# A change to a kernel

A Trainium2 kernel in Tile. Each change is traced through the code before it is run; then its result is given, and at the end why.

## The inputs

From the reference program:

~~~python
D_MODEL = 1024
BATCH = 1
SEQ = 1024
DEPTH = 1
GRID_W = 64
D_MIX = D_MODEL
D_CONV = D_MIX // 2
D_ATTN = D_MIX - D_CONV
HEAD_DIM = 64
N_HEADS = D_ATTN // HEAD_DIM
CONV_WIDTH = 31
NA_ROWS = 8
NA_COLS = 16
D_FF = -(-8 * D_MODEL // (3 * 256)) * 256
D_IN = 2 * D_CONV + 3 * D_ATTN
EPS = 1e-6
kernel_name = "hybrid_conformer_conv_neighbourhood_attn_block"
_drawn_inputs = setup_inputs
def setup_inputs(seed: int = 0) -> dict:
    key = jax.random.key(seed)
    ks = jax.random.split(key, 16)
    f32 = jnp.float32
    n = lambda k, shape, s: (jax.random.normal(k, shape, f32) * s).astype(f32)
    return {
        "x": n(ks[0], (BATCH, SEQ, D_MODEL), 1.0),
        "norm1_g": 1.0 + n(ks[1], (DEPTH, D_MODEL), 0.02),
        "w_in": n(ks[2], (DEPTH, D_MODEL, D_IN), D_MODEL ** -0.5),
        "q_norm_g": 1.0 + n(ks[3], (DEPTH, HEAD_DIM), 0.02),
        "k_norm_g": 1.0 + n(ks[4], (DEPTH, HEAD_DIM), 0.02),
        "rpb": n(ks[5], (DEPTH, N_HEADS, 2 * NA_ROWS - 1, 2 * NA_COLS - 1), 0.1),
        "dw_kernel": n(ks[6], (DEPTH, CONV_WIDTH, D_CONV), CONV_WIDTH ** -0.5),
        "dw_bias": n(ks[7], (DEPTH, D_CONV), 0.02),
        "conv_ln_g": 1.0 + n(ks[8], (DEPTH, D_CONV), 0.02),
        "conv_ln_b": n(ks[9], (DEPTH, D_CONV), 0.02),
        "w_out": n(ks[10], (DEPTH, D_MIX, D_MODEL), D_MIX ** -0.5),
        "norm2_g": 1.0 + n(ks[11], (DEPTH, D_MODEL), 0.02),
        "w_gate": n(ks[12], (DEPTH, D_MODEL, D_FF), D_MODEL ** -0.5),
        "w_up": n(ks[13], (DEPTH, D_MODEL, D_FF), D_MODEL ** -0.5),
        "w_down": n(ks[14], (DEPTH, D_FF, D_MODEL), D_FF ** -0.5),
    }
def setup_inputs(seed=0):
    import zlib
    import numpy as np
    out = dict(_drawn_inputs(seed))
    spreads = {}
    factors = {'norm1_g': 5.151,
     'q_norm_g': 8.0,
     'k_norm_g': 8.0,
     'rpb': 5.783,
     'dw_bias': 11.391,
     'conv_ln_g': 19.796,
     'conv_ln_b': 19.197,
     'norm2_g': 4.093}
    for name, (base, spread) in spreads.items():
        noise = np.random.default_rng([zlib.crc32(name.encode()), seed]).standard_normal(out[name].shape)
        drawn = base * np.exp(spread * noise) if base else spread * noise
        out[name] = __import__('jax').numpy.asarray(drawn.astype(out[name].dtype))
    for name, factor in factors.items():
        out[name] = (out[name] * factor).astype(out[name].dtype)
    return out
~~~

## The kernel

This version passes the check below. Parts that the changes do not touch are left out, as marked.

~~~python
import numpy as np
import concourse.bass as bass
import concourse.tile as tile
from concourse import bacc, bass_utils, mybir
F32 = mybir.dt.float32
F32R = mybir.dt.float32r
AF = mybir.ActivationFunctionType
OP = mybir.AluOpType
PSUM = bass.MemoryType.PSUM
P = 128
D = 1024
S = 1024
KB = D // P
DC = 512
NH = 8
HD = 64
CW = 31
FF = 2816
FB = FF // P
EPS = 1e-6
NEG = -1e30
GW = 64
AR = 12
SIDE = ((16, 17, 18, 19, 20, 21, 22),) * 2 + ((16, 17, 18, 19, 20, 21, 22, 23, 24),) + (tuple(range(16, 28)),)
WIN = ((0, 24, 8), (8, 32, 0), (24, 32, 0), (40, 24, 0))
def layout(v):
    f = {k: np.asarray(a)[0] for k, a in v.items()}
    w_in = f["w_in"]
    ag = w_in[:, :2 * DC].reshape(KB, P, 8, P).transpose(2, 1, 0, 3)
    qkv = w_in[:, 2 * DC:].reshape(4, 2, P, 3, 512).transpose(3, 0, 2, 1, 4)
    gu = np.stack([f["w_gate"], f["w_up"]]).reshape(2, KB, P, FB, P).transpose(3, 0, 2, 1, 4)
    order = [m + h * FB // 2 for m in range(FB // 2) for h in range(2)]
    gs = gu[order[:4]].reshape(4, 2, P, 2, 512)
    wq = f["w_out"].reshape(2, 2, 2, P, 2, 512)[::-1].transpose(0, 4, 1, 3, 2, 5)
    w4 = np.stack([np.concatenate([wq[k, d].ravel(), gs[:, d, :, k].ravel()]) for k in range(2) for d in range(2)])
    wd = f["w_down"].reshape(FB, P, D)
    par = np.concatenate([
        f["norm1_g"].reshape(KB, P).T,
        f["dw_kernel"].reshape(CW, 4, P).transpose(2, 1, 0).reshape(P, 4 * CW),
        f["dw_bias"].reshape(4, P).T,
        f["conv_ln_g"].reshape(4, P).T,
        f["conv_ln_b"].reshape(4, P).T,
        np.concatenate([f["q_norm_g"]] * 2)[:, None],
        np.concatenate([f["k_norm_g"]] * 2)[:, None],
    ], axis=1)
    out = {
        "x": f["x"],
        "xt": f["x"].T.reshape(4, 2, P, 2, 512).transpose(3, 0, 2, 1, 4),
        "ag": ag.reshape(8, P, KB * P),
        "qkv": qkv.reshape(3, 4, P, 1024),
        "w4": w4.reshape(4, 256, 2048),
        "gu": gu.reshape(FB, 2, P, KB * P),
        "wd": wd,
        "g2": f["norm2_g"][None],
        "rpb": f["rpb"],
        "par": par,
    }
    return {k: np.ascontiguousarray(a) for k, a in out.items()}
def body(tc, a):
    from contextlib import ExitStack
    with ExitStack() as ctx:
        build(ctx, tc, a)
def build(ctx, tc, a):
    nc = tc.nc
    pe, act, dve, pool = nc.tensor, nc.scalar, nc.vector, nc.gpsimd
    sb = ctx.enter_context(tc.tile_pool(name="sb", bufs=1))
    ps = ctx.enter_context(tc.tile_pool(name="ps", bufs=1, space=PSUM))
    ctx.enter_context(tc.manual_schedule())
    dr = ctx.enter_context(tc.tile_pool(name="dr", bufs=1, space=bass.MemoryType.DRAM))
    def T(tag, shape, bufs, name, dt=F32):
        return sb.tile(shape, dt, tag=tag, bufs=bufs, name=name)
    def G(name, dt=F32):
        return T("G", [P, 1024], 22, name, dt)
    def R(name):
        return T("R", [P, 1024], 3, name)
    def H(name, dt=F32):
        return T("H", [P, 4096], 6, name, dt)
    def ST(name, dt=F32):
        return T("st", [P, 512], 5, name, dt)
    def SM(name, n=8):
        return T("sm", [P, 8], 16, name)[:, :n]
    def lr(w):
        return w[:, :512], w[:, 512:]
    def mm(name):
        return ps.tile([P, 512], F32, tag="mm", bufs=4, name=name)
    def tp(name):
        return ps.tile([P, 512], F32, tag="tp", bufs=2, name=name)
    def cv(name):
        return ps.tile([P, 1024], F32, tag="cv", bufs=1, name=name)
    def split(hi, lo, src, sub=(pool,)):
        act.copy(hi, src)
        n = src.shape[-1] // len(sub)
        for i, eng in enumerate(sub):
            sl = slice(i * n, (i + 1) * n)
            eng.tensor_tensor(*[w[..., sl] for w in (lo, src, hi.bitcast(F32))], OP.subtract)
    def mac(acc, l, r, start, stop):
        (lh, ll), (rh, rl) = l, r
        pe.matmul(acc, lh, rh, start=start, stop=False, skip_group_check=True)
        pe.matmul(acc, lh, rl, start=False, stop=False, skip_group_check=True)
        pe.matmul(acc, ll, rh, start=False, stop=stop, skip_group_check=True)
    woven = []
    def weave():
        if woven:
            woven.pop(0)()
    def unravel():
        while woven:
            weave()
    chunks, raws = [], {}
    pos = [0, 0]
    def want(src, name, dst, sub=(pool,)):
        chunks.append((src, name, dst, sub))
    def issue():
        if pos[0] < len(chunks):
            src, name, _, _ = chunks[pos[0]]
            raws[pos[0]] = R(name + "r")
            d = raws[pos[0]]
            if len(src.shape) == 3:
                d = d.rearrange("p (k m) -> p k m", k=src.shape[1])
            nc.sync.dma_start(d, src)
            pos[0] += 1
    def take(n=1, ahead=True):
        for _ in range(n):
            i = pos[1]
            while pos[0] <= i:
                issue()
            _, _, dst, sub = chunks[i]
            hi, lo = dst()
            split(hi, lo, raws.pop(i), sub)
            pos[1] += 1
            if ahead and pos[0] < i + 4:
                issue()
    def take_parts(jobs, n=4, sub=pool):
        i = pos[1]
        hi, lo = chunks[i][2]()
        w = 1024 // n
        def part(o):
            sl = slice(o, o + w)
            split(hi[:, sl], lo[:, sl], raws[i][:, sl], (sub,))
            if o + w == 1024:
                raws.pop(i)
                issue()
        pos[1] += 1
        jobs.extend(lambda o=o: part(o) for o in range(0, 1024, w))
    def g_pair(name, into):
        def dst():
            hl = (G(name + "h", F32R), G(name + "l", F32R))
            into.append(hl)
            return hl
        return dst
    wn = {n: [] for n in range(3)}
    wag = {(i, c): [] for i in range(2) for c in range(4)}
    for k2 in range(4):
        want(a["qkv"][1, k2], f"wk{k2}", g_pair(f"wk{k2}", wn[1]), (dve, pool))
    for c in range(4):
        for i in (1, 0):
            want(a["ag"][4 * i + c], f"ag{i}{c}", g_pair(f"ag{i}{c}", wag[i, c]))
    for n in (0, 2):
        for k2 in range(4):
            want(a["qkv"][n, k2], f"w{n}{k2}", g_pair(f"w{n}{k2}", wn[n]))
    BLK = {"B11": 0, "B12": 1, "B21": 2, "B22": 3}
    pw = {n: dr.tile([256, 2048], F32, name=n) for n in ("P1", "P2", "P3", "P4")}
    wq = {}
    def block(n):
        return a["w4"][BLK[n]] if n in BLK else pw[n]
    def sum_steps():
        def copy(n, m):
            return lambda: nc.sync.dma_start(pw[n], block(m))
        def add(n, m):
            return lambda: pool.dma_start(pw[n], block(m), accum_op=OP.add, max_dma_last_dim=2048)
        return [[copy("P1", "B12"), copy("P3", "B12")], [], [add("P1", "B11"), add("P3", "B22")], [],
                [copy("P2", "P1")], [], [add("P2", "B22")], [], [copy("P4", "P2")], [], [add("P4", "B21")]]
    def wq_dst(n, j):
        def dst():
            if j == 0:
                wq[n] = H(f"w{n}", F32R)
            return [wq[n][:, o + j * 1024:o + j * 1024 + 1024] for o in (0, 2048)]
        return dst
    for n in ("B11", "P3", "P4", "P2", "P1", "B21", "B22"):
        for j in range(2):
            want(block(n)[64 * j:64 * j + 64].rearrange("r (h e) -> (r h) e", h=2), f"{n}{j}", wq_dst(n, j))
    hT = [[H(f"hT{h}{w}", F32R).rearrange("p (k s) -> p k s", s=512) for w in range(2)] for h in range(2)]
    x_t, xr = {}, {}
    FIRST, SECOND, ALL = slice(0, 256), slice(256, 512), slice(0, 512)
    def load_x(t):
        x_t[t] = G(f"x{t}")
        nc.sync.dma_start(x_t[t], a["x"][t * P:(t + 1) * P, :])
    def load_xt(h, kp, sl):
        if (h, kp) not in xr:
            xr[h, kp] = G(f"xt{h}{kp}").rearrange("p (k s) -> p k s", s=512)
        nc.sync.dma_start(xr[h, kp][:, :, sl], a["xt"][h, kp][:, :, sl])
    for kp in range(4):
        load_xt(0, kp, FIRST)
# ... lines 193 to 196 left out
    par = T("par", [P, 146], 1, "par")
# ... lines 198 to 202 left out
    eps = T("eps", [P, 1], 1, "eps")
    dve.memset(eps, EPS)
    warm = SM("warm", 1)
# ... lines 206 to 211 left out
    t1 = [dr.tile([NH, 16, 15, ncol], F32, name=f"t1{ty}") for ty, ncol in enumerate((24, 32, 24))]
    tf = {(rh, ty): dr.tile([8, 16, NH, AR * t1[ty].shape[-1]], F32, name=f"tf{rh}{ty}")
          for rh in range(2) for ty in range(3)}
    def rstd_of(ss, scale, name):
        n = ss.shape[-1]
        sd = SM(name + "d", n)
        act.activation(sd, ss, AF.Sqrt, bias=eps, scale=scale)
        r = SM(name + "r", n)
        dve.reciprocal(r, sd)
        return r
    r1 = T("r1", [P, 8], 1, "r1")
    def h_split(h, k, sl):
        src = xr[h, k // 2][:, k % 2, sl]
        hi, lo = [w[:, k, sl] for w in hT[h]]
        act.activation(hi, src, AF.Copy, scale=g1[:, k:k + 1])
        dve.scalar_tensor_tensor(lo, src, g1[:, k:k + 1], hi.bitcast(F32), OP.mult, OP.subtract)
    def bn_sum(t, ss=None):
        st, mv = T("bn", [P, 2, 6], 2, f"sb{t}"), SM(f"sv{t}", 2)
        ss = SM(f"s1{t}", 1) if ss is None else ss
        for i in range(2):
            dve.bn_stats(st[:, i], x_t[t][:, i * 512:(i + 1) * 512])
        dve.bn_aggr(mv, st)
        dve.scalar_tensor_tensor(ss, mv[:, 0:1], mv[:, 0:1], mv[:, 1:2], OP.mult, OP.add)
        return ss, 1.0
    def sq_sum(t):
        ss = SM(f"s1{t}", 1)
        act.activation(cv(f"j{t}"), x_t[t], AF.Square, accum_out=ss)
        return ss, 1.0 / D
    def stats1(t):
        ss, scale = (bn_sum if t % 2 else sq_sum)(t)
        sd = SM(f"sd1{t}", 1)
        act.activation(sd, ss, AF.Sqrt, bias=eps, scale=scale)
        dve.reciprocal(r1[:, t:t + 1], sd)
    rb = []
    def r_rows(h):
        if not rb:
            rb.append(G("rb"))
        pt = tp(f"rb{h}")
        for i in range(4):
            pe.transpose(pt[:, i * P:(i + 1) * P], r1[:, 4 * h + i:4 * h + i + 1].to_broadcast([P, P]), ident)
        dve.tensor_copy(rb[0][:, h * 512:(h + 1) * 512], pt)
    def nat(n, t):
        z = mm(f"z{n}{t}")
        h, o = divmod(t * P, 512)
        for k in range(KB):
            mac(z, [q[:, k, o:o + P] for q in hT[h]],
                [q[:, (k % 2) * 512:(k % 2) * 512 + 512] for q in wn[n][k // 2]], k == 0, k == KB - 1)
            weave()
        return z
    u = []
    def span(t):
        lo, hi = max(0, 15 - t), min(S, S + 15 - t)
        return slice(lo, hi), slice(lo + t - 15, hi + t - 15)
# ... lines 265 to 302 left out
    def side():
        next(sides, None)
    conv = conv_taps()
    def pump(n):
        for _ in range(n):
            if not next(conv, False):
                return
    qT, kT = H("qT").rearrange("p (c s) -> p c s", s=S), H("kT").rearrange("p (c s) -> p c s", s=S)
    def head_sq(n, t, z):
# ... lines 312 to 322 left out
        sd = SM(f"d{n}{t}")
        act.activation(sd, ss, AF.Sqrt, bias=eps, scale=1.0 / HD)
        return sd
    def head_scale(n, t, z, sd):
        r = SM(f"r{n}{t}")
        dve.reciprocal(r, sd)
        dve.tensor_scalar(r, r, r1[:, t:t + 1], None, op0=OP.mult)
        zn = ST(f"zn{n}{t}")
        dve.tensor_tensor(zn.rearrange("p (h d) -> p h d", d=HD), z.rearrange("p (h d) -> p h d", d=HD),
                          r[:, :, None].to_broadcast([P, NH, HD]), OP.mult)
        return zn
    def head_T(n, t, zn):
        pt = tp(f"zt{n}{t}")
        for c in range(4):
            pe.transpose(pt[:, c * P:(c + 1) * P], zn[:, c * P:(c + 1) * P], ident)
        if n == 0:
            q5 = qT.rearrange("p c (h b i j) -> p c h b i j", h=2, b=4, j=16)
            p5 = pt.rearrange("p (c i b j) -> p c i b j", c=4, i=2, j=16)
            for i in range(2):
                act.activation(q5[:, :, t // 4, :, 2 * (t % 4) + i, :], p5[:, :, i], AF.Copy, scale=qgs)
        else:
            act.activation(kT[:, :, t * P:(t + 1) * P], pt.rearrange("p (c s) -> p c s", s=P), AF.Copy, scale=kg)
    vd = dr.tile([S, 512], F32, name="vd")
    def value_out(t, z):
        vs = ST(f"vs{t}")
        act.activation(vs, z, AF.Copy, scale=r1[:, t:t + 1])
        nc.scalar.dma_start(vd[t * P:(t + 1) * P, :], vs)
    pend = []
    def step(post=None, n_taps=4):
        todo = pend[:]
        pend.clear()
        if post is not None:
            pend.append(post)
        behind()
        for f in todo:
            f(n_taps)
        if not todo:
            pump(n_taps)
        side()
    def head_post(n, t, z):
        def f(n_taps):
            sd = head_sq(n, t, z)
            pump(1 if n == 0 else 2)
            zn = head_scale(n, t, z, sd)
            pump(1)
            woven.extend([lambda: None] * 7)
            woven.append(lambda: head_T(n, t, zn))
            if n == 0:
                side()
        return f
    def glu_step(c, h, part, accs, extra=None):
        acc = accs[part] = mm(f"gl{c}{h}{part}")
        w = [q.rearrange("p (k m) -> p k m", m=P) for q in wag[1 - part, c][0]]
        for k in range(KB):
            mac(acc, [q[:, k, :] for q in w], [q[:, k, :] for q in hT[h]], k == 0, k == KB - 1)
            weave()
        if extra:
            extra(0)
        def gate(n_taps):
            sg = accs["sg"] = ST(f"sg{c}{h}")
            row = rb[0][:, h * 512:(h + 1) * 512]
            dve.tensor_tensor(sg, acc, row, OP.mult)
            act.activation(sg, sg, AF.Sigmoid)
            dve.tensor_tensor(sg, sg, row, OP.mult)
            pump(n_taps - 1)
        def val(n_taps):
            if h == 0:
                u.append([G(f"u{c}"), False])
            dve.tensor_tensor(u[c][0][:, h * 512:(h + 1) * 512], acc, accs["sg"], OP.mult)
            u[c][1] = h == 1
            pump(3)
        step((gate, val)[part])
# ... lines 395 to 398 left out
        def fill1(ty):
            n = 15 * t1[ty].shape[-1]
            nc.sync.dma_start(t1[ty].rearrange("h j u b -> (h j) (u b)"), neg[:, :n])
        def fill2(rh, ty):
            n = 3 * AR * t1[ty].shape[-1] if ty != 1 else 2 * AR * 32
            for o in range(0, NH * AR * t1[ty].shape[-1], n):
                w = min(n, NH * AR * t1[ty].shape[-1] - o)
                nc.sync.dma_start(tf[rh, ty].rearrange("i j h c -> (i j) (h c)")[:, o:o + w], neg[:, :w])
        def run(ty, j):
            b0, shift = ((max(j - 8, 0), 15), (j, 7), (min(j, 8), 7))[ty]
            o = b0 - j + shift
            nc.sync.dma_start(t1[ty][:, j, :, b0:b0 + 16], a["rpb"][:, :, o:o + 16])
        def rows_of(rh, ty, i):
            ncol = t1[ty].shape[-1]
            a0 = max(i - 4, 0) if rh == 0 else min(i, 4)
            u0 = a0 - i + (7 if rh == 0 else 3)
            nc.sync.dma_start(tf[rh, ty][i, :, :, a0 * ncol:(a0 + 8) * ncol],
                              t1[ty][:, :, u0:u0 + 8, :].rearrange("h j u b -> j h (u b)"))
# ... lines 417 to 425 left out
    def behind(n=6):
        for _ in range(n):
            if aside_dma:
                aside_dma.pop(0)()
    def project(n, t, post):
        z = nat(n, t)
        step(post(n, t, z))
    zs = [mm(f"z1{t}") for t in range(2)]
    for kp in range(4):
        parts = []
# ... lines 436 to 456 left out
    pend.extend(head_post(1, t, zs[t]) for t in range(2))
# ... lines 458 to 477 left out
    act.activation(ss, ss, AF.Sqrt, bias=eps)
# ... lines 479 to 483 left out
    for t in range(4, 8):
        project(1, t, head_post)
        if t in (4, 6):
            take()
        if t == 4:
            bias_tables()
    for c in range(1, 4):
        for h in range(2):
            accs = {}
            for part in range(2):
                glu_step(c, h, part, accs)
                if c < 3 and part == 0 or c == 3 and (h, part) != (1, 1):
                    take(2 if c == 3 and h == part == 0 else 1)
    steps = sum_steps()
    def aside_sum():
        for f in steps.pop(0) if steps else ():
            f()
    for t in range(8):
        project(0, t, head_post)
        aside_sum()
        if t % 2 == 0:
            take()
    def table(rh, ty):
        n = AR * t1[ty].shape[-1]
        src = tf[rh, ty].rearrange("i j h c -> (i j) (h c)")
        if rh == 0 and ty == 0:
            parts = [(G(f"tab{k}")[:, :n * min(3, NH - 3 * k)], 3 * k) for k in range(3)]
        else:
            parts = [(H(f"tab{rh}{ty}")[:, :NH * n], 0)]
        heads = []
        for w, h0 in parts:
            nc.sync.dma_start(w, src[:, h0 * n:h0 * n + w.shape[-1]])
            heads += [w[:, o:o + n] for o in range(0, w.shape[-1], n)]
        return heads
    vwt, vw = {}, {}
    def load_vw(cb, g):
        c0, ncol, _ = WIN[cb]
        if g % 2 == 0:
            vwt[cb, g // 2] = G(f"vw{cb}{g}").rearrange("p (g d) -> p g d", d=512)
        vw[cb, g] = vwt[cb, g // 2][:4 * ncol, g % 2, :]
        nc.sync.dma_start(vw[cb, g], vd.rearrange("(r c) d -> r c d", c=GW)[g * 4:g * 4 + 4, c0:c0 + ncol, :])
    k4 = kT.rearrange("p c (r w) -> p c r w", w=GW)
    order = [(rh, cb) for cb in (0, 3, 1, 2) for rh in range(2)]
    tab, es, pTs, os_, at, sums, pp = {}, {}, {}, {}, {}, {}, {}
    def score_mm(i):
        s_, hp = divmod(i, 4)
        rh, cb = order[s_]
        t = rh * 4 + cb
        c0, ncol, _ = WIN[cb]
        out = []
        for hh in range(2):
            s = mm(f"s{i}{hh}")[:, :AR * ncol]
            pe.matmul(s, qT[hh * HD:(hh + 1) * HD, hp, t * P:(t + 1) * P],
                      k4[hh * HD:(hh + 1) * HD, hp, rh * 4:rh * 4 + AR, c0:c0 + ncol], start=True, stop=True)
            out.append(s)
        return out
    def score_exp(i, ss):
        s_, hp = divmod(i, 4)
        rh, cb = order[s_]
        n = AR * WIN[cb][1]
        e = es[i] = G(f"e{i}").rearrange("p (h n) -> p h n", h=2)[:, :, :n]
        rs = SM(f"rs{i}", 2)
        for hh in range(2):
            mx = SM(f"mx{i}{hh}", 1)
            dve.tensor_tensor_reduce(out=e[:, hh], in0=ss[hh], in1=tab[rh, cb][2 * hp + hh], scale=-1.0,
                                     scalar=3.0e38, op0=OP.add, op1=OP.min, accum_out=mx)
            act.activation(e[:, hh], e[:, hh], AF.Exp, bias=mx, scale=-1.0, accum_out=rs[:, hh:hh + 1])
        sums[i] = rs
    def score_norm(i):
        rs = sums.pop(i)
        dve.reciprocal(rs, rs)
        for hh in range(2):
            pool.tensor_scalar(es[i][:, hh], es[i][:, hh], rs[:, hh:hh + 1], 1.0, op0=OP.mult, op1=OP.mult)
    def flip(i):
        s_, hp = divmod(i, 4)
        m = 4 * WIN[order[s_][1]][1]
        pp[i] = cv(f"p{i}")
        for hh in range(2):
            pt = pp[i][:, hh * 512:hh * 512 + 384]
            for g in range(3):
                pe.transpose(pt[:m, g * P:(g + 1) * P], es[i][:, hh, g * m:(g + 1) * m], ident)
        pTs[i] = G(f"pT{i}").rearrange("p (n h q) -> p n h q", h=2, q=P)[:m, :3]
    def flip_out(i, hh):
        m = pTs[i].shape[0]
        (dve.tensor_copy, act.copy)[hh](pTs[i][:, :, hh], pp[i][:m, hh * 512:hh * 512 + 384].rearrange(
            "p (n q) -> p n q", q=P))
    def weigh(i):
        s_, hp = divmod(i, 4)
        rh, cb = order[s_]
        if hp == 0:
            os_[s_] = tp(f"o{s_}").rearrange("p (c q) -> p c q", c=4)
        for g in range(3):
            for hh in range(2):
                c = (2 * hp + hh) * HD
                pe.matmul(os_[s_][hh * HD:(hh + 1) * HD, hp], vw[cb, rh + g][:, c:c + HD], pTs[i][:, g, hh],
                          start=g == 0, stop=g == 2)
    rowf, diff, a11 = [], [], {}
    def evac_hi(s_):
        rh, cb = order[s_]
        if rh == 0:
            if not rowf:
                rowf.extend(G(f"rf{j}").rearrange("p (c b q) -> p c b q", c=2, b=4) for j in range(2))
            for j in range(2):
                act.copy(rowf[j][:, :, cb], os_[s_][:, 2 * j:2 * j + 2])
        else:
            a11[cb] = [w.rearrange("p (c q) -> p c q", c=4) for w in lr(G(f"a11{cb}", F32R))]
            act.copy(a11[cb][0], os_[s_])
    def evac_lo(s_, js=(0, 1)):
        rh, cb = order[s_]
        if rh == 0:
            return
        if not diff:
            diff.extend(G(f"df{j}").rearrange("p (c b q) -> p c b q", c=2, b=4) for j in range(2))
        for j in js:
            cs = slice(2 * j, 2 * j + 2)
            hi, lo = [w[:, cs] for w in a11[cb]]
            dve.tensor_tensor(lo, os_[s_][:, cs], hi.bitcast(F32), OP.subtract)
            dve.tensor_tensor(diff[j][:, :, cb], os_[s_][:, cs], rowf[j][:, :, cb], OP.subtract)
    def value(t):
        aside_sum()
        z = nat(2, t)
        step(lambda n_taps: (value_out(t, z), pump(n_taps)))
    jobs = []
    def load_window(cb):
        for g in range(4):
            load_vw(cb, g)
    for t in range(6):
        value(t)
        if t == 2:
            while aside_dma:
                behind()
            tab[0, 0] = table(0, 0)
# ... lines 616 to 620 left out
    s0 = score_mm(0)
# ... lines 622 to 625 left out
    s1 = score_mm(1)
# ... lines 627 to 633 left out
    xd = dr.tile([S, D], F32, name="xd")
    x2, xn, qop = {}, {}, {}
    def lhs(p, c, cb):
        if p == "n1":
            return [w[:, c] for w in a11[cb]]
        q, o = qop[LHS[p]], c * 512 + cb * P
        return [q[:, o:o + P], q[:, 2048 + o:2048 + o + P]]
    LHS = {"n7": "Q3", "n4": "A22", "n6": "Q2", "n5": "Q1", "n2": "A12", "n3": "Q4"}
    RHS = {"n1": "B11", "n7": "P3", "n4": "P4", "n6": "P2", "n5": "P1", "n2": "B21", "n3": "B22"}
    CB = (0, 3, 1, 2)
    def proj(p, cb, acc, cs=range(4), start=True):
        w = wq[RHS[p]]
        for c in cs:
            mac(acc, lhs(p, c, cb), [w[:, o + c * 512:o + c * 512 + 512] for o in (0, 2048)],
                start and c == 0, c == 3)
            weave()
    def q_split(n, f, j, eng):
        if j == 0:
            qop[n] = H(n, F32R)
        split(*[qop[n][:, o + j * 1024:o + j * 1024 + 1024] for o in (0, 2048)],
              f[j].rearrange("p c b q -> p (c b q)"), (eng,))
    wide = []
    def four(name):
        n = len(wide)
        wide.append(lr(cv(name)) if n % 4 == 0 else wide[n - 1] if n % 4 == 1 else None)
        return wide[n][n % 4] if n % 4 < 2 else tp(name)
    def conv_T(t):
        y = four(f"y{t}")
        for c in range(4):
            pe.transpose(y[:, c * P:(c + 1) * P], u[c][0][:, t * P:(t + 1) * P], ident)
        return y
    cs = {}
    def conv_stats(t, y):
        st6, mv, sd = SM(f"bs{t}", 6), SM(f"bm{t}", 2), SM(f"bd{t}", 1)
        dve.bn_stats(st6, y)
        dve.bn_aggr(mv, st6)
        act.activation(sd, mv[:, 1:2], AF.Sqrt, bias=eps)
        cs[t] = y, mv, sd
        if 1 <= t <= 4:
            conv_scale(t - 1)
        if t >= 4:
            conv_scale(t)
    def conv_scale(t):
        y, mv, sd = cs.pop(t)
        r = SM(f"br{t}", 1)
        dve.reciprocal(r, sd)
        if t % 2 == 0:
            xx = G(f"xh{t}")
            xh.extend([xx[:, :512], xx[:, 512:]])
        if t >= 6:
            dve.tensor_scalar(xh[t], y, mv[:, 0:1], r, op0=OP.subtract, op1=OP.mult)
        else:
            nb = SM(f"bb{t}", 1)
            dve.scalar_tensor_tensor(nb, mv[:, 0:1], -1.0, r, OP.mult, OP.mult)
            act.activation(xh[t], y, AF.Identity, bias=nb, scale=r)
    def conv_silu(h, c):
        y = four(f"z{h}{c}")
        for i in range(4):
            pe.transpose(y[:, i * P:(i + 1) * P], xh[4 * h + i][:, c * P:(c + 1) * P], ident)
        act.activation(y, y, AF.Silu, bias=lnb[:, c:c + 1], scale=lng[:, c:c + 1])
        n = ("A22", "A12")[h]
        if c == 0:
            qop[n] = H(n, F32R)
        tiles = lambda w: w.rearrange("p (b i j) -> p i b j", b=4, j=16)
        hi, lo = [tiles(qop[n][:, o + c * 512:o + c * 512 + 512]) for o in (0, 2048)]
        y4 = y.rearrange("p (i b j) -> p i b j", b=4, j=16)
        split(hi, lo, y4, (dve,))
        d, r = [tiles(w[c // 2][:, c % 2].rearrange("p b q -> p (b q)")) for w in (diff, rowf)]
        dve.tensor_tensor(d, y4, d, OP.subtract if h else OP.add)
        if h == 0:
            dve.tensor_tensor(r, r, y4, OP.subtract)
    def rows(ap, t):
        rh, cb = divmod(t, 4)
        return ap.rearrange("(h i w) d -> h i w d", h=2, w=GW)[rh, :, cb * 16:cb * 16 + 16, :]
    def load_x2(t):
        x2[t] = G(f"x2{t}")
        nc.sync.dma_start(x2[t], rows(a["x"], t))
    def put(t, d, acc, op=OP.add, eng=dve):
        w = x2[t][:, d * 512:(d + 1) * 512]
        eng.tensor_tensor(w, w, acc, op)
    xh, pb = [], {}
    def fill(*cs):
        if 0 not in pb:
            act.activation(warm, eps, AF.Sqrt)
            pb[0] = mm("n10")
        proj("n1", 0, pb[0], cs)
    def read(p, cb):
        acc = pb[cb]
        if p == "n1":
            put(4 + cb, 0, acc)
            put(4 + cb, 1, acc, OP.subtract)
        elif p == "n7":
            put(cb, 1, acc, OP.subtract)
            put(cb, 0, acc)
        elif p in ("n4", "n6"):
            put(cb, 0, acc, OP.add if p == "n4" else OP.subtract)
        elif p == "n5":
            put(cb, 1, acc)
            put(4 + cb, 1, acc)
            norm2(cb)
        elif p == "n2":
            put(4 + cb, 0, acc)
        else:
            put(4 + cb, 1, acc)
            norm2(4 + cb)
    for i in range(2, 32 + 2):
        if i == 5:
            tab[0, 1] = tab[0, 2] = table(0, 1)
        if i == 9:
            tab[1, 1] = tab[1, 2] = table(1, 1)
        if i in (6, 12):
            load_window(i // 6)
        if i in (14, 22):
            take_parts(jobs)
        if i < 32:
            ss = score_mm(i)
        if i >= 32:
            fill(*((0, 1) if i == 32 else (2,)))
        if i < 33:
            score_norm(i - 1)
        flip(i - 2)
        flip_out(i - 2, 1)
        if i < 32:
            score_exp(i, ss)
        flip_out(i - 2, 0)
        if i > 2:
            weigh(i - 3)
            if i % 4 == 2:
                evac_hi(i // 4 - 1)
            elif i > 6 and i % 4 in (0, 3):
                evac_lo((i + 1) // 4 - 2, (0,) if i % 4 == 3 else (1,))
        if jobs and i % 4 < 2:
            jobs.pop(0)()
    fill(3)
    sd2 = {}
    def norm2(t):
        nc.sync.dma_start(xd[t * P:(t + 1) * P, :], x2[t])
        ss = SM(f"s2{t}", 1)
        act.activation(cv(f"jk{t}"), x2[t], AF.Square, accum_out=ss)
        sd2[t] = SM(f"r2{t}d", 1)
        act.activation(sd2[t], ss, AF.Sqrt, bias=eps, scale=1.0 / D)
    def norm2_out(t):
        r = SM(f"r2{t}r", 1)
        dve.reciprocal(r, sd2[t])
        xn[t] = G(f"xn{t}")
        dve.scalar_tensor_tensor(xn[t], x2[t], r, g2b, OP.mult, OP.mult)
    HK, QF = KB // 2, FB // 2
    raws2, top, tsum = {}, {}, {}
    ms = [m + h * QF for m in range(QF) for h in range(2)]
    SRC = {"m6": "P2", "m5": "P1", "m7": "P3", "m3": "B22", "m4": "P4"}
    firsts = [(i, None) for i in range(4)] + [(p, pr) for pr in range(2) for p in SRC]
    queue = firsts + [(i, j) for i in range(4, FB) for j in range(2)]
    def next_raw():
        if queue:
            n, j = key = queue.pop(0)
            raws2[key] = R(f"gu{n}{j}")
            if n in SRC:
                src = block(SRC[n])[128 + 64 * j:192 + 64 * j].rearrange("(i r) (h e) -> (r h) i e", i=2, h=4)
                nc.sync.dma_start(raws2[key].rearrange("p (i e) -> p i e", i=2), src)
            else:
                nc.sync.dma_start(raws2[key], a["gu"][ms[n], j or 0])
    def t_sums(i, ns):
        (b11, b21), (b12, b22) = lr(raws2[i, 0]), lr(raws2[i, 1])
        for n in ns:
            if n in (1, 3):
                tsum[i, n // 2] = G(f"ts{i}{n}")
            p1, p2 = lr(tsum[i, 0])
            o, l, r = ((p1, b11, b12), (p2, p1, b22), (None, b12, b22), (None, p2, b21))[n - 1]
            dve.tensor_tensor(lr(tsum[i, 1])[n - 3] if o is None else o, l, r, OP.add)
    ORDER = ("m1", "m6", "m2", "m5", "m7", "m3", "m4")
    products = [(i, p) for k in (0, 2) for p in ("m1", "m2") for i in (k, k + 1)]
# ... lines 805 to 808 left out
        for _ in range(n):
# ... lines 810 to 828 left out
    sn, sop, xT = {}, {}, {}
    def s_sum(t, ns, eng):
        (x11, x12), (x21, x22) = lr(xT[t]), lr(xT[t + 4])
        for n in ns:
# ... lines 833 to 844 left out
    s4 = []
    def s_rows(n, t):
        return {"S1": lambda: sn[t][:, :512], "S2": lambda: sn[t][:, 512:], "S3": lambda: xT[t + 4][:, :512],
                "A22": lambda: xT[t + 4][:, 512:]}[n]()
    def s_split(n, t, eng=dve):
        if n == "S4":
            if t == 0:
# ... lines 852 to 862 left out
    def turn(t, j):
# ... lines 864 to 869 left out
        if j == 0:
            xT[t] = G(f"xT{t}")
        w = lr(xT[t])[j]
        if t < 4:
            hi, lo = [q[:, 4 * j:4 * j + 4, t * P:(t + 1) * P] for q in h2]
            p3 = pt.rearrange("p (k s) -> p k s", s=P)
            act.copy(hi, p3)
            act.copy(w, pt)
            rest.append(lambda: dve.tensor_tensor(lo, p3, hi.bitcast(F32), OP.subtract))
        else:
            act.copy(w, pt)
    g2b = G("g2b")
    nc.sync.dma_start(g2b, a["g2"].to_broadcast([P, D]))
    skip = lambda: None
    cs = {}
    def T_(t):
        return lambda: conv_stats(t, conv_T(t))
    def weaves(n, **at):
        row = [[] for _ in range(n)]
        for k, fs in at.items():
            row[int(k[1:])].extend(fs if isinstance(fs, (list, tuple)) else [fs])
        woven.extend(lambda fs=fs: [f() for f in fs] for fs in row)
    def QS(n, f, j, eng):
        return lambda: q_split(n, f, j, eng)
    def C(h, c):
        return lambda: conv_silu(h, c)
    def N(t):
        return lambda: norm2_out(t)
    def U(t, j):
        return lambda: turn(t, j)
    def SS(t, *ns, eng=dve):
        return lambda: s_sum(t, ns, eng)
    def SP(n, t, eng=dve):
        return lambda: s_split(n, t, eng)
    lo2 = lambda: rest.pop(0)()
    def group(p, cbs=CB):
        for cb in cbs:
            more = p in ("n7", "n5")
            if not more:
                pb[cb] = mm(f"{p}{cb}")
            proj(p, cb, pb[cb], start=not more)
            read(p, cb)
    for cb in CB:
        load_x2(4 + cb)
    conv_stats(0, conv_T(0))
    weaves(12, s0=lambda: (weigh(31), evac_hi(7), evac_lo(7)), s1=T_(1), s2=T_(2), s3=[T_(3), lambda: read("n1", 0)],
           s4=QS("Q3", diff, 0, pool), s5=T_(4), s6=take, s7=T_(5), s8=QS("Q3", diff, 1, pool), s9=T_(6), s10=take, s11=T_(7))
    group("n1", CB[1:])
    for cb in CB:
        load_x2(cb)
    act.activation(warm, eps, AF.Silu)
    weaves(16, s1=C(0, 0), s3=take, s4=C(0, 1), s7=C(0, 2), s9=QS("Q2", diff, 0, pool), s10=C(0, 3), s11=take, s13=C(1, 0),
           s15=QS("Q2", diff, 1, pool))
    group("n7")
    weaves(16, s0=C(1, 1), s2=take, s3=C(1, 2), s6=C(1, 3), s8=QS("Q1", rowf, 0, pool), s10=take, s11=QS("Q1", rowf, 1, dve))
    group("n4")
    weaves(16, s0=take, s1=QS("Q4", diff, 0, dve), s4=QS("Q4", diff, 1, pool), s6=take)
    group("n6")
    weaves(16, s1=take, s6=take, s9=N(0), s13=N(3))
    group("n5")
    for _ in range(3):
        next_raw()
    weaves(16, s0=take, s1=[N(1), U(0, 0)], s2=U(0, 1), s3=[lo2, lo2], s4=U(3, 0), s5=[U(3, 1), N(2)], s6=[lo2, lo2],
           s7=U(1, 0), s8=U(1, 1), s9=[lo2, lo2, prep], s10=[U(2, 0), take], s11=U(2, 1), s12=[lo2, lo2], s13=prep)
    group("n2")
    weaves(16, s3=prep, s7=prep, s9=N(4), s12=U(4, 0), s13=[U(4, 1), N(7)], s15=SS(0, 1, 2))
    group("n3")
    sop["A11"], sop["A12"] = ([[w[:, o + k] for k in range(HK)] for w in h2] for o in (0, HK))
    plan = {
        0: dict(s0=U(7, 0), s1=[U(7, 1), N(5)], s2=SP("S2", 0), s3=SS(3, 1, 2)),
        1: dict(s0=U(5, 0), s1=[U(5, 1), N(6)], s2=SP("S2", 3), s3=SS(1, 1, 2)),
        2: dict(s0=U(6, 0), s1=[U(6, 1), lambda: act.activation(warm, eps, AF.Silu)], s2=SP("S2", 1), s3=SS(2, 1, 2)),
        3: dict(s0=SP("S2", 2), s2=SP("S1", 0), s3=SP("S1", 3)),
        4: dict(s0=SP("S1", 1), s1=SP("S1", 2), s2=SS(0, 3), s3=SS(3, 3)),
        5: dict(s0=SS(1, 3), s1=SS(2, 3), s2=SS(0, 4, eng=pool), s3=SS(3, 4, eng=pool)),
        6: dict(s0=SS(1, 4, eng=pool), s1=SS(2, 4, eng=pool), s3=SP("S3", 0)),
        7: dict(s1=SP("S3", 3), s3=SP("S3", 1)),
        8: dict(s1=SP("S3", 2)),
        9: dict(s1=SP("S4", 0), s3=SP("S4", 1)),
        10: dict(s1=SP("S4", 2)),
# ... lines 950 to 953 left out
    sd = dr.tile([QF, P, 7 * 512], F32, name="sd")
    LEFT = {"m1": "A11", "m2": "A12", "m3": "S4", "m4": "A22", "m5": "S1", "m6": "S2", "m7": "S3"}
    gt, bank, sl, u2, late = {}, {}, {}, {}, []
    def product(i, p):
        w = {"m1": "A", "m2": "A", "m7": "D", "m4": "D"}.get(p, "B")
        if p in ("m1", "m6", "m7"):
            bank[i, w] = (tp if w == "D" else mm)(f"{w}{i}")
        acc, (th, tl), s = bank[i, w], top.pop((i, p)), sop[LEFT[p]]
        for k in range(HK):
            mac(acc, [q[:, k * P:(k + 1) * P] for q in (th, tl)], [s[h][k] for h in range(2)],
                k == 0 and p in ("m1", "m6", "m7"), k == HK - 1)
            weave()
        return acc
# ... lines 967 to 992 left out
            def f():
                dve.tensor_tensor(r, acc, r, OP.mult)
                keep(i, 1, r)
# ... lines 996 to 1008 left out
            def f(n):
                o, x, y, op = ((s1, g21, g22, OP.add), (s2, s1, g11, OP.subtract),
                               (s3, g11, g21, OP.subtract), (s4, g12, s2, OP.subtract))[n]
                dve.tensor_tensor(o, x, y, op)
                if n in (1, 3):
                    nc.sync.dma_start(sd[k][:, n // 2 * 1024:n // 2 * 1024 + 1024], q[n // 2])
            extra.extend(lambda n=n: f(n) for n in range(4))
    seen, extra = set(), []
    SEQ = ("m1", "m2", "m6", "m5", "m7", "m3", "m4")
    COL = {"m1": 4, "m2": 5, "m6": 1, "m5": 0, "m7": 2, "m3": 3, "m4": 6}
    items = [(p, k) for p in SEQ for k in range(QF)]
    wd, sraw, blk, t2, ops, om = {}, {}, {}, {}, {}, {}
    def load_wd(k, h):
        if k not in wd:
            wd[k] = G(f"wd{k}")
        nc.sync.dma_start(wd[k][:, h * 512:(h + 1) * 512], a["wd"][k, :, h * 512:(h + 1) * 512])
# ... lines 1025 to 1039 left out
    def t2_at(k):
        if 0 not in t2:
            t2[0] = H("t2")
        return (t2[0] if k < 8 else om["m1"])[:, k % 8 * 512:k % 8 * 512 + 512]
# ... lines 1044 to 1060 left out
        src = {"m1": lambda: w1[:, :512], "m2": lambda: w2[:, :512], "m3": lambda: w2[:, 512:],
               "m4": lambda: w2[:, :512], "m5": lambda: w1[:, :512], "m7": lambda: w1[:, 512:],
               "m6": lambda: t2_at(k)}[p]()
# ... lines 1064 to 1067 left out
    def prep_items(n):
        for _ in range(n):
            prep_item(n_prep[0])
            n_prep[0] += 1
# ... lines 1072 to 1090 left out
    GA = [mm(f"A{t}d") for t in range(4)]
    GB = [tp("B0d"), tp("B1d"), *lr(cv("B2d"))]
    res = {}
    def load_res(p, t):
        tok, d = {"m2": (0, 0), "m3": (0, 1), "m4": (1, 0), "m7": (1, 1)}[p]
        res[p, t] = ST(f"res{p}{t}")
        nc.sync.dma_start(res[p, t], xd[(4 * tok + t) * P:(4 * tok + t + 1) * P, d * 512:(d + 1) * 512])
    def store(p, t, w):
        tok, d = {"m2": (0, 0), "m3": (0, 1), "m4": (1, 0), "m7": (1, 1)}[p]
        (nc.scalar if p == "m4" else nc.sync).dma_start(
            rows(a["out"], 4 * tok + t)[:, :, d * 512:(d + 1) * 512], w)
    def quarter(w, o, t):
        return w[:, o + t * 512:o + t * 512 + 512]
# ... lines 1104 to 1122 left out
    def add_res(p, t):
        w = {"m7": quarter(om["u"], 2048, t), "m3": quarter(om["m1"], 2048, t), "m4": quarter(om["u"], 0, t)}[p]
        pool.tensor_tensor(w, w, res[p, t], OP.add)
    def down(n, t):
        p, k = items[n]
        acc, q = (GA if p in ("m1", "m2", "m7", "m4") else GB)[t], ops[n]
        mac(acc, [q[:, h, t * P:(t + 1) * P] for h in range(2)], [q[:, 2 + h] for h in range(2)],
            k == 0 and p in ("m1", "m6", "m7"), k == QF - 1)
# ... lines 1131 to 1153 left out
def kernel(**inputs):
    arrays = layout(inputs)
    nc = bacc.Bacc("TRN2", target_bir_lowering=False, num_devices=1)
    aps, ins = {}, {}
    for k, v in arrays.items():
        ins[f"in_{k}"] = v
        aps[k] = nc.dram_tensor(f"in_{k}", v.shape, mybir.dt.from_np(v.dtype), kind="ExternalInput").ap()
    aps["out"] = nc.dram_tensor("out_0_dram", (S, D), F32, kind="ExternalOutput").ap()
    with tile.TileContext(nc) as tc:
        body(tc, aps)
    r = bass_utils.run_bass_kernel_spmd(nc, [ins], core_ids=[0])
    return r.results[0]["out_0_dram"][None]
~~~

## The check

Each version is built for the chip and then run in the instruction-level simulator with its race detector on. The run must end, and the outputs must be finite and agree with the reference within bounds. A version can fail by a data race, a semaphore race, a deadlock, NaN or inf, wrong values, a read of memory that it has not written, or a refusal by the build. The simulator fills memory that was never written with NaN and refuses most reads of bytes that still belong to an earlier tile. Tile gives a tile its slot at its first write; tiles of one tag take their slots in the order in which the code first writes them, while other ready work may be reordered; a deadlock over slots is found when the kernel is built. The race detector takes semaphore waits and drains, with what follows from them, as order. Queue order serves between TensorE's matmuls and transposes, except in the row-tile case below; on another engine it does not order a compute instruction's write after an earlier compute instruction's read, whatever the distance. It also counts as data races, when nothing orders them, two engines on one PSUM bank and 32-partition quadrant, reads included; two matmuls from different row tiles of one tiling mode into one bank and quadrant; and two Pool instructions in which different Q7 cores both read or both write the same 16 partitions, the cores being counted from each operand's start partition. A wait on an engine's compute instruction covers its earlier compute instructions. Most reads of SBUF or PSUM bytes last written under another tensor's name are refused, padding included.

## Change 1, to the kernel above

~~~diff
--- before.py
+++ after.py
@@ -4,6 +4,7 @@
 from concourse import bacc, bass_utils, mybir
 F32 = mybir.dt.float32
 F32R = mybir.dt.float32r
+I32 = mybir.dt.int32
 AF = mybir.ActivationFunctionType
 OP = mybir.AluOpType
 PSUM = bass.MemoryType.PSUM
@@ -32,7 +33,8 @@
     order = [m + h * FB // 2 for m in range(FB // 2) for h in range(2)]
     gs = gu[order[:4]].reshape(4, 2, P, 2, 512)
     wq = f["w_out"].reshape(2, 2, 2, P, 2, 512)[::-1].transpose(0, 4, 1, 3, 2, 5)
-    w4 = np.stack([np.concatenate([wq[k, d].ravel(), gs[:, d, :, k].ravel()]) for k in range(2) for d in range(2)])
+    pairs = [(k, d) for k in range(2) for d in range(2)]
+    w4, g4 = [np.stack(w) for w in ([wq[k, d] for k, d in pairs], [gs[:, d, :, k] for k, d in pairs])]
     wd = f["w_down"].reshape(FB, P, D)
     par = np.concatenate([
         f["norm1_g"].reshape(KB, P).T,
@@ -48,7 +50,8 @@
         "xt": f["x"].T.reshape(4, 2, P, 2, 512).transpose(3, 0, 2, 1, 4),
         "ag": ag.reshape(8, P, KB * P),
         "qkv": qkv.reshape(3, 4, P, 1024),
-        "w4": w4.reshape(4, 256, 2048),
+        "w4": w4.reshape(4, P, 2048),
+        "g4": g4.reshape(4, P, 2048),
         "gu": gu.reshape(FB, 2, P, KB * P),
         "wd": wd,
         "g2": f["norm2_g"][None],
@@ -158,17 +161,20 @@
         for k2 in range(4):
             want(a["qkv"][n, k2], f"w{n}{k2}", g_pair(f"w{n}{k2}", wn[n]))
     BLK = {"B11": 0, "B12": 1, "B21": 2, "B22": 3}
-    pw = {n: dr.tile([256, 2048], F32, name=n) for n in ("P1", "P2", "P3", "P4")}
+    pw = {(w, n): dr.tile([P, 2048], F32, name=f"{w}{n}") for w in ("w4", "g4") for n in ("P1", "P2", "P3", "P4")}
     wq = {}
-    def block(n):
-        return a["w4"][BLK[n]] if n in BLK else pw[n]
-    def sum_steps():
-        def copy(n, m):
-            return lambda: nc.sync.dma_start(pw[n], block(m))
-        def add(n, m):
-            return lambda: pool.dma_start(pw[n], block(m), accum_op=OP.add, max_dma_last_dim=2048)
-        return [[copy("P1", "B12"), copy("P3", "B12")], [], [add("P1", "B11"), add("P3", "B22")], [],
-                [copy("P2", "P1")], [], [add("P2", "B22")], [], [copy("P4", "P2")], [], [add("P4", "B21")]]
+    def block(w, n):
+        return a[w][BLK[n]] if n in BLK else pw[w, n]
+    def sum_steps(w, parts):
+        h = P // parts
+        def put_(n, m, i):
+            return lambda: nc.sync.dma_start(pw[w, n][i * h:i * h + h], block(w, m)[i * h:i * h + h])
+        def add(n, m, i):
+            return lambda: pool.dma_start(pw[w, n][i * h:i * h + h], block(w, m)[i * h:i * h + h], accum_op=OP.add,
+                                          max_dma_last_dim=2048)
+        return [f(n, m, i) for n, l, r in (("P3", "B12", "B22"), ("P1", "B12", "B11"), ("P2", "P1", "B22"),
+                                           ("P4", "P2", "B21"))
+                for f, m in ((put_, l), (add, r)) for i in range(parts)]
     def wq_dst(n, j):
         def dst():
             if j == 0:
@@ -177,7 +183,7 @@
         return dst
     for n in ("B11", "P3", "P4", "P2", "P1", "B21", "B22"):
         for j in range(2):
-            want(block(n)[64 * j:64 * j + 64].rearrange("r (h e) -> (r h) e", h=2), f"{n}{j}", wq_dst(n, j))
+            want(block("w4", n)[64 * j:64 * j + 64].rearrange("r (h e) -> (r h) e", h=2), f"{n}{j}", wq_dst(n, j))
     hT = [[H(f"hT{h}{w}", F32R).rearrange("p (k s) -> p k s", s=512) for w in range(2)] for h in range(2)]
     x_t, xr = {}, {}
     FIRST, SECOND, ALL = slice(0, 256), slice(256, 512), slice(0, 512)
@@ -494,13 +500,18 @@
                 glu_step(c, h, part, accs)
                 if c < 3 and part == 0 or c == 3 and (h, part) != (1, 1):
                     take(2 if c == 3 and h == part == 0 else 1)
-    steps = sum_steps()
+    steps = sum_steps("w4", 2)
+    late_steps = sum_steps("g4", 1)
     def aside_sum():
-        for f in steps.pop(0) if steps else ():
-            f()
+        if steps:
+            steps.pop(0)()
+    def gate_sum(n=1):
+        for _ in range(n):
+            late_steps.pop(0)()
     for t in range(8):
         project(0, t, head_post)
-        aside_sum()
+        if t % 2:
+            aside_sum()
         if t % 2 == 0:
             take()
     def table(rh, ty):
@@ -600,7 +611,8 @@
             dve.tensor_tensor(lo, os_[s_][:, cs], hi.bitcast(F32), OP.subtract)
             dve.tensor_tensor(diff[j][:, :, cb], os_[s_][:, cs], rowf[j][:, :, cb], OP.subtract)
     def value(t):
-        aside_sum()
+        if t % 2:
+            aside_sum()
         z = nat(2, t)
         step(lambda n_taps: (value_out(t, z), pump(n_taps)))
     jobs = []
@@ -652,40 +664,39 @@
             qop[n] = H(n, F32R)
         split(*[qop[n][:, o + j * 1024:o + j * 1024 + 1024] for o in (0, 2048)],
               f[j].rearrange("p c b q -> p (c b q)"), (eng,))
-    wide = []
+    wide = [None] * 3
     def four(name):
         n = len(wide)
         wide.append(lr(cv(name)) if n % 4 == 0 else wide[n - 1] if n % 4 == 1 else None)
         return wide[n][n % 4] if n % 4 < 2 else tp(name)
     def conv_T(t):
-        y = four(f"y{t}")
+        y = mm(f"y{t}")
         for c in range(4):
             pe.transpose(y[:, c * P:(c + 1) * P], u[c][0][:, t * P:(t + 1) * P], ident)
         return y
-    cs = {}
-    def conv_stats(t, y):
-        st6, mv, sd = SM(f"bs{t}", 6), SM(f"bm{t}", 2), SM(f"bd{t}", 1)
+    mvs = par[:, 8:24].rearrange("p (t n) -> p t n", n=2)
+    rc = par[:, 24:32]
+    def conv_norm(t):
+        y = conv_T(t)
+        st6 = SM(f"bs{t}", 6)
         dve.bn_stats(st6, y)
-        dve.bn_aggr(mv, st6)
-        act.activation(sd, mv[:, 1:2], AF.Sqrt, bias=eps)
-        cs[t] = y, mv, sd
-        if 1 <= t <= 4:
-            conv_scale(t - 1)
-        if t >= 4:
-            conv_scale(t)
-    def conv_scale(t):
-        y, mv, sd = cs.pop(t)
-        r = SM(f"br{t}", 1)
-        dve.reciprocal(r, sd)
+        dve.bn_aggr(mvs[:, t], st6)
         if t % 2 == 0:
-            xx = G(f"xh{t}")
-            xh.extend([xx[:, :512], xx[:, 512:]])
-        if t >= 6:
-            dve.tensor_scalar(xh[t], y, mv[:, 0:1], r, op0=OP.subtract, op1=OP.mult)
-        else:
-            nb = SM(f"bb{t}", 1)
-            dve.scalar_tensor_tensor(nb, mv[:, 0:1], -1.0, r, OP.mult, OP.mult)
-            act.activation(xh[t], y, AF.Identity, bias=nb, scale=r)
+            xh.extend(lr(G(f"xh{t}")))
+        act.copy(xh[t], y)
+    def rsqrt(out, v, name):
+        n = v.shape[-1]
+        w, g, q = SM(name + "w", n), SM(name + "g", n), SM(name + "q", n)
+        dve.tensor_scalar(w, v, EPS, None, op0=OP.add)
+        dve.tensor_scalar(g.bitcast(I32), w.bitcast(I32), 1, None, op0=OP.logical_shift_right)
+        dve.tensor_scalar(g.bitcast(I32), g.bitcast(I32), -1.0, float(0x5F3759DF), op0=OP.mult, op1=OP.add)
+        for i in range(3):
+            dve.tensor_tensor(q, g, g, OP.mult)
+            dve.scalar_tensor_tensor(q, q, 0.25 ** i, w, OP.mult, OP.mult)
+            dve.scalar_tensor_tensor(g, q, -3.0, g, OP.add, OP.mult)
+        dve.tensor_scalar(out, g, -0.125, None, op0=OP.mult)
+    def conv_scale(t, eng):
+        eng.tensor_scalar(xh[t], xh[t], mvs[:, t, 0:1], rc[:, t:t + 1], op0=OP.subtract, op1=OP.mult)
     def conv_silu(h, c):
         y = four(f"z{h}{c}")
         for i in range(4):
@@ -698,6 +709,13 @@
         hi, lo = [tiles(qop[n][:, o + c * 512:o + c * 512 + 512]) for o in (0, 2048)]
         y4 = y.rearrange("p (i b j) -> p i b j", b=4, j=16)
         split(hi, lo, y4, (dve,))
+        if h == c == 0:
+            tails.append(lambda: conv_diff(h, c, y4))
+        else:
+            conv_diff(h, c, y4)
+    tails = []
+    def conv_diff(h, c, y4):
+        tiles = lambda w: w.rearrange("p (b i j) -> p i b j", b=4, j=16)
         d, r = [tiles(w[c // 2][:, c % 2].rearrange("p b q -> p (b q)")) for w in (diff, rowf)]
         dve.tensor_tensor(d, y4, d, OP.subtract if h else OP.add)
         if h == 0:
@@ -714,7 +732,6 @@
     xh, pb = [], {}
     def fill(*cs):
         if 0 not in pb:
-            act.activation(warm, eps, AF.Sqrt)
             pb[0] = mm("n10")
         proj("n1", 0, pb[0], cs)
     def read(p, cb):
@@ -743,8 +760,10 @@
             tab[1, 1] = tab[1, 2] = table(1, 1)
         if i in (6, 12):
             load_window(i // 6)
-        if i in (14, 22):
+        if i in (10, 15, 20, 25):
             take_parts(jobs)
+        if i % 3 == 1 and steps:
+            aside_sum()
         if i < 32:
             ss = score_mm(i)
         if i >= 32:
@@ -756,13 +775,22 @@
         if i < 32:
             score_exp(i, ss)
         flip_out(i - 2, 0)
+        if i % 3 == 0 and i < 27:
+            conv_norm(i // 3 - 1)
+        if i == 27:
+            rsqrt(rc, mvs[:, :, 1], "rc")
+        if 28 <= i < 32:
+            conv_scale(i - 28, dve)
+        if i == 33:
+            act.activation(warm, eps, AF.Silu)
+            conv_silu(0, 0)
         if i > 2:
             weigh(i - 3)
             if i % 4 == 2:
                 evac_hi(i // 4 - 1)
             elif i > 6 and i % 4 in (0, 3):
                 evac_lo((i + 1) // 4 - 2, (0,) if i % 4 == 3 else (1,))
-        if jobs and i % 4 < 2:
+        if jobs:
             jobs.pop(0)()
     fill(3)
     sd2 = {}
@@ -788,7 +816,7 @@
             n, j = key = queue.pop(0)
             raws2[key] = R(f"gu{n}{j}")
             if n in SRC:
-                src = block(SRC[n])[128 + 64 * j:192 + 64 * j].rearrange("(i r) (h e) -> (r h) i e", i=2, h=4)
+                src = block("g4", SRC[n])[64 * j:64 * j + 64].rearrange("(i r) (h e) -> (r h) i e", i=2, h=4)
                 nc.sync.dma_start(raws2[key].rearrange("p (i e) -> p i e", i=2), src)
             else:
                 nc.sync.dma_start(raws2[key], a["gu"][ms[n], j or 0])
@@ -882,8 +910,6 @@
     nc.sync.dma_start(g2b, a["g2"].to_broadcast([P, D]))
     skip = lambda: None
     cs = {}
-    def T_(t):
-        return lambda: conv_stats(t, conv_T(t))
     def weaves(n, **at):
         row = [[] for _ in range(n)]
         for k, fs in at.items():
@@ -909,29 +935,36 @@
                 pb[cb] = mm(f"{p}{cb}")
             proj(p, cb, pb[cb], start=not more)
             read(p, cb)
+    def CS(t):
+        return lambda: conv_scale(t, pool)
     for cb in CB:
         load_x2(4 + cb)
-    conv_stats(0, conv_T(0))
-    weaves(12, s0=lambda: (weigh(31), evac_hi(7), evac_lo(7)), s1=T_(1), s2=T_(2), s3=[T_(3), lambda: read("n1", 0)],
-           s4=QS("Q3", diff, 0, pool), s5=T_(4), s6=take, s7=T_(5), s8=QS("Q3", diff, 1, pool), s9=T_(6), s10=take, s11=T_(7))
+    weaves(12, s0=lambda: (weigh(31), evac_hi(7), evac_lo(7)), s1=QS("Q3", diff, 0, pool), s2=lambda: tails.pop()(), s3=lambda: read("n1", 0),
+           s4=QS("Q3", diff, 1, pool), s6=C(0, 1), s10=take)
     group("n1", CB[1:])
     for cb in CB:
         load_x2(cb)
-    act.activation(warm, eps, AF.Silu)
-    weaves(16, s1=C(0, 0), s3=take, s4=C(0, 1), s7=C(0, 2), s9=QS("Q2", diff, 0, pool), s10=C(0, 3), s11=take, s13=C(1, 0),
-           s15=QS("Q2", diff, 1, pool))
+    gate_sum(2)
+    weaves(16, s0=CS(4), s1=C(0, 2), s2=CS(5), s5=take, s7=CS(6), s9=C(0, 3), s10=CS(7), s13=QS("Q2", diff, 0, pool))
     group("n7")
-    weaves(16, s0=C(1, 1), s2=take, s3=C(1, 2), s6=C(1, 3), s8=QS("Q1", rowf, 0, pool), s10=take, s11=QS("Q1", rowf, 1, dve))
+    gate_sum(2)
+    weaves(16, s0=C(1, 0), s2=QS("Q2", diff, 1, pool), s4=take, s6=C(1, 1), s9=take, s12=QS("Q1", rowf, 0, pool))
     group("n4")
-    weaves(16, s0=take, s1=QS("Q4", diff, 0, dve), s4=QS("Q4", diff, 1, pool), s6=take)
+    gate_sum()
+    weaves(16, s0=C(1, 2), s2=take, s5=C(1, 3), s7=QS("Q1", rowf, 1, pool), s10=take, s13=QS("Q4", diff, 0, pool))
     group("n6")
-    weaves(16, s1=take, s6=take, s9=N(0), s13=N(3))
+    gate_sum()
+    weaves(16, s1=take, s3=QS("Q4", diff, 1, pool), s6=take, s9=N(0), s13=N(3))
     group("n5")
+    gate_sum()
+    while pos[0] < len(chunks):
+        issue()
     for _ in range(3):
         next_raw()
     weaves(16, s0=take, s1=[N(1), U(0, 0)], s2=U(0, 1), s3=[lo2, lo2], s4=U(3, 0), s5=[U(3, 1), N(2)], s6=[lo2, lo2],
            s7=U(1, 0), s8=U(1, 1), s9=[lo2, lo2, prep], s10=[U(2, 0), take], s11=U(2, 1), s12=[lo2, lo2], s13=prep)
     group("n2")
+    gate_sum()
     weaves(16, s3=prep, s7=prep, s9=N(4), s12=U(4, 0), s13=[U(4, 1), N(7)], s15=SS(0, 1, 2))
     group("n3")
     sop["A11"], sop["A12"] = ([[w[:, o + k] for k in range(HK)] for w in h2] for o in (0, HK))
~~~

### Trace

1. Hunks in order.
- `I32` added; `layout` splits old `w4` [4,256,2048] into `w4` and `g4`, each [4,128,2048].
- `pw` becomes eight DRAM tiles; `sum_steps(w, parts)` is a flat list; readers use `block("w4")`, `block("g4")`.
- `aside_sum` pops one DMA, on odd t; `gate_sum` pops g4 steps.
- `wide` starts with 3 entries; `conv_T` uses tag mm; `conv_norm`, `rsqrt`, `conv_scale` work in `par[:, 8:32]`; `conv_diff` deferred for (0,0).
- Attention loop: four `take_parts`, conv work, jobs every trip.
- Weave plans re-dealt; `while pos[0] < len(chunks): issue()` added.

2. Layout. `wq[k, d]` holds 2·128·2·512 = 262144 = 128·2048 elements, the old rows 0..127; `gs[:, d, :, k]` holds 4·128·512 = 262144, the old rows 128..255. The read `128 + 64*j` becoming `64*j` addresses the same data.

3. Chunk numbering. wk 0-3, ag 4-11, wq 12-15, wv 16-19, B11 20,21, P3 22,23, P4 24,25, P2 26,27, P1 28,29, B21 30,31, B22 32,33. The old takes after the attention starts: 2 `take_parts`, then 2+2+2+2+2+2 = 14, the chunks 20..33. So pos[1] = 20 at the loop start, with chunks 20, 21, 22 issued if three are kept ahead (`pos[0] < i + 4`). New takes: 4, then 1+1+2+2+2+2 = 14. The count agrees.

4. Are the w4 sums traced before their readers? Steps: 0,1 put P3; 2,3 add P3; 4-7 P1; 8-11 P2; 12-15 P4. The q loop pops 0..3 at t = 1,3,5,7. With three chunks ahead, chunk 22 (P3 rows 0:64) is issued by the take of chunk 19; the q loop takes at t = 0,2,4,6 only. The glu loop takes 2+2+4 = 8 plus 2 before; if the q loop takes 16..19 with three chunks ahead, chunk 22 is issued at t = 6 and needs step 2, the add of rows 0:64, popped at t = 5. With the t = 0 take as 16, t = 6 is 19: issue follows step 2. In the old code the P3 add was step 2, at t = 2, so an earlier issue is not excluded by it; q needs chunks 12-15 before t = 0 and v needs 16-19 before `value(0)`, which fixes the q-loop takes as 16..19 unless left-out lines 616-633 take more. Rows 0:64 are then complete by one trip.
`value` pops at t = 1,3,5 and probably 7 (left out): steps 4..7. Loop pops at i = 4,7,...,25: steps 8..15. Chunk issues, with three ahead: `take_parts` at i = 10 runs jobs at 10..13, issuing 23 (P3 rows 64:128, done). i = 15 issues 24 at i = 18: P4 rows 0:64. P4 steps: 12 at i = 16, 13 at 19, 14 (add rows 0:64) at 22, 15 at 25.

5. Following that. At i = 15 `take_parts` takes chunk 21; jobs pop at 15,16,17,18 under `if jobs:`; the last part runs `raws.pop(i); issue()`. With three chunks ahead, pos[0] was 23 before i = 13, 24 after, so i = 18 issues chunk 24, `block("w4","P4")[0:64]`. At that point only step 12 (put P2 rows 0:64 into P4) is traced; the add of B21 is traced at i = 22. Tile orders the add after the read, so wq["P4"] j = 0 would hold P2 without B21: finite, wrong. Chunk 25 would then be issued at i = 23: rows 64:128 put at 19, added at 25, again too early. This depends on the lookahead.

6. Is the lookahead 3? Old code: P4 was complete after 11 calls, before the loop, so the old code says nothing. `take`: after chunk i, `pos[0] < i + 4` issues one, and R has 3 bufs, so chunks i+1..i+3 are outstanding if primed. The new `while pos[0] < len(chunks): issue()` before n2 tests this: at that point 12 takes are done, pos[1] = 32; with lookahead 3, pos[0] = 34 already and the loop would be empty. Its addition suggests a smaller lookahead, or `take(ahead=False)` in left-out lines. With `next_raw` ×3 on R following while 32, 33 are untaken, order on tag R needs 32 and 33 written first, which the old code had: so old pos[0] = 34 at pos[1] = 32, lookahead at least 2, and each take issues at most one. The new code has the same count, so the loop is empty in either case and gives no evidence. Lookahead 2 case: chunk 24 issued at i = 23, after step 14 at 22; chunk 25 at i = 28, after step 15 at 25. That fits the schedule exactly. With lookahead 2, chunk 22 issues at i = 13, P3 long done. With lookahead 3, chunk 22 fits by one trip. The priming lies in lines 193-196 and 436-456, left out; `ahead=False` exists and lowers it. Not decided by printed lines.

7. g4 sums. Eight steps: put/add P3, put/add P1, put P2, add P2, put P4 (before n2), add P4 (before n3). `queue` reads four firsts, then m6 (P2), m5, m7, m3, m4 (P4). Three `next_raw` plus two `prep` in n2 reach at most about entry 5 (P2, done); m4 is entry 9, and the add precedes n3. `prep` is left out; if each pulls one raw, P4 is read after its add.

8. `par` reuse. Columns 8..131 are `dw_kernel`; 8:32 are taps of c = 0. Writes start at i = 3, under the same tile, so Tile orders them after tap reads traced earlier. `conv_norm(0)` transposes all four `u[c]` at i = 3, needing the conv finished; whether lines 616-633 drain `pump` is left out. The old first read came after the loop, and no `pump` appears in the loop, so the conv was complete before it.

9. `rsqrt`. The shift is a bit op on int32. The seed `-g + 0x5F3759DF` goes through fp32, losing low bits, harmless for a seed. Iteration 0: g1 = (w g² − 3)g = −2·Newton. Iteration 1 scales by 1/4: g2 = (w y² − 3)(−2y) = 4y'. Iteration 2 by 1/16: g3 = −8y''. Times −0.125 gives y''. Correct; three steps from 3% error reach fp32. Whether the builder accepts fp immediates on int32 tensors: the Trainium skill does not say.

10. Slots. `four` with n = 3: tp, then cv halves, tp, tp, cv halves, tp. At i = 33 z00 takes a tp slot; os_[6] frees at `evac_lo(6,(0,))` at i = 31 and (1,) at i = 32, os_[7] holds the other. z00 is held to `tails` at s2, after `evac_lo(7)`; Q3 j = 0 splits `diff[0]` at s1 before it is modified, j = 1 at s4 before C(0,2). Tag mm: on every third trip up to i = 24, y adds a third tile beside two scores, freed after `bn_stats` and `act.copy`. Tag G holds four more xh and two more pairs are H, with wq B11, P3 now both live in the loop beside qT, kT and tables: H has 6 slots, qT, kT, B11, P3, tab01, tab11, plus earlier tables and `tab[1,0]`, which free by i ≈ 17. P3 first written at i = 20 fits. G totals cannot be formed.

11. PSUM banks: `bn_stats` and `act.copy` both read y; Tile serializes same-bank pairs of two engines. Pool `conv_scale` uses operands starting at partition 0, in SBUF.

12. Forecast. The main risk is the early read of P4 (step 5), wrong values if the lookahead is 3; the step timing matches lookahead 2 exactly, closed by `if i % 3 == 1 and steps` popping step 14 at i = 22 before the issue at 23. Slot deadlock on G or H and refusal of the int32 op rank next. A pass is narrowly the likeliest single outcome.

Verdict before the run: it passes the check (chance of passing: 42 in 100).

### Result

The version deadlocked.

~~~text
DeadlockException: Deadlock detected!
Tile wB11_2435 (needed by I-2470, InstTensorCopy from kernel.py::94) is waiting for a slot of tag 'H' of pool 'sb' (bufs=6); all of that tag's slots are held by kT_114, qT_113, tab01_2245, tab02_1978, tab11_2392, tab12_2143.
If the tiles on a line above must be live at the same time, raise bufs= for their tag or give some of them another tag.
  line 1195, in kernel: with tile.TileContext(nc) as tc:
~~~

## Trying a fix

The act.copy I-2470 in split waits for tag H. Slots: kT, qT, tab01, tab11 (loaded at i = 5 and 9), tab02 and tab12. `order` gives tab02 scores 8 to 11, tab12 12 to 15. Change 1 starts take_parts at i = 10 instead of 14, so that trip's job writes B11 before score_exp(11), tab02's last reader. tab01 and tab11 are needed longer. The repair tried here puts B11's first write after that reader; i = 11 does so, since jobs pop at the trip's end, and its four jobs finish before i = 15. More H slots would cost SBUF that pool `sb` does not have left. Separately, trace step 5 stands: with three chunks ahead, i = 18 reads P4 rows 0:64 before their add at 22. Left-out lines likely fix the lookahead, so the sums move to even trips.

~~~diff
--- before.py
+++ after.py
@@ -761,7 +761,7 @@
         if i in (6, 12):
             load_window(i // 6)
-        if i in (10, 15, 20, 25):
+        if i in (11, 15, 20, 25):
             take_parts(jobs)
-        if i % 3 == 1 and steps:
+        if i % 2 == 0 and steps:
             aside_sum()
         if i < 32:
~~~

B11 now takes tab02's slot at the end of trip 11, and P3 at i = 20 finds tab12's free. Eight remaining sums run at i = 2 to 16, before P4's chunk is issued at 18 at the earliest. Tag G counts to exactly 22 at i = 15 and 21, without slack. That count, the int32 immediates in rsqrt and any left-out holder of a slot are the remaining risks; a pass is somewhat likelier than not. Chance of passing: 62 in 100.

The patched version passed the check.

The run confirms that the slot deadlock is gone; the patched version was not run on a chip. Moving the take cures the fault for the check and gives up one trip of B11's head start. Another place, not tried, is to load `table(1, 1)` only after `score_exp(11)`, from trip 12 on: B11 could then take the slot of `tab[1, 0]` on trip 10, and the new table is first read on trip 20. The hunk on sums was not tested alone: "trace step 5 stands" overstates a guess at left-out lines. The "Eight remaining sums" and the count of G rest on such lines too.

## Why change 1 failed

Tag H has 6 slots (`T("H", [P, 4096], 6, ...)`), and a waiting tile gets one only after the last reader of some holder. All six holders in the message are still read on trip 11 or later. The message does not print the edge that closes the cycle; likely trip 11's work stands behind the waiting copy under `tc.manual_schedule()`.

What protected these lines before was `if i in (14, 22)`: B11 was taken on trip 14, already after the last read, on trip 11, of the table for cb = 3, rh = 0. The condition `if jobs and i % 4 < 2` only put its first write off further, to trip 16.

On a chip. The build stops while the instructions are being ordered, so no program exists and nothing reaches a chip.

The trace in hindsight. Step 10 went wrong: "H has 6 slots, qT, kT, B11, P3, tab01, tab11, plus earlier tables and `tab[1,0]`, which free by i ≈ 17. P3 first written at i = 20 fits." It tested the P3 tile only and assumed that B11, its first write moved from trip 16 to 10, had a slot. Its bound "by i ≈ 17" was true but too loose to decide: `tab[1, 0]` is last read on trip 7, the cb = 3 tables on 11 and 15. The same step also gave os_[6] the wrong release, with no effect on the result: `order[6]` has rh = 0, so `evac_lo` returns at once and the last read is `evac_hi(6)` on trip 30.

The P4 suspicion of steps 3 to 6 is not settled by the printed lines: it needs three chunks issued ahead, which steps 3 to 5 suppose and step 6 rightly leaves open. The patched version also moved the sums, so its pass neither shows nor refutes that fault.

To carry over. When a change moves the first write of a pooled tile to an earlier trip, count the live tiles of its tag at that exact trip from each holder's last read, for every moved allocation and not only the last one.
